# A change to a kernel

A Trainium2 kernel in raw Bass. Each change is traced through the code before it is run; then its result is given, and at the end why.

## The inputs

From the reference program:

~~~python
D_MODEL = 1024
BATCH = 1
SEQ = 256
DEPTH = 2
PLE_DIM = 256
SC_WIDTH = 512
SC_CONV = 3
GLA_HEADS = 4
GLA_DK = 64
GLA_DV = 128
GLA_GATE_RANK = 16
GLA_TAU = 16.0
GLA_CHUNK = 64
MLA_HEADS = 4
MLA_NOPE = 128
MLA_ROPE = 64
MLA_V = 128
MLA_Q_RANK = 256
MLA_KV_RANK = 128
ROPE_THETA = 10000.0
Q_BLOCK = 128
N_GROUPS = 8
EXPERTS_PER_GROUP = 8
N_EXPERTS = N_GROUPS * EXPERTS_PER_GROUP
TOP_K = 2
EXPERT_HIDDEN = 256
MOE_BLOCK = 128
DN_ALPHA = (2 * DEPTH) ** 0.25
DN_BETA = (8 * DEPTH) ** -0.25
LN_EPS = 1e-5
RMS_EPS = 1e-6
GLA_QK = GLA_HEADS * GLA_DK
GLA_VW = GLA_HEADS * GLA_DV
MLA_QK = MLA_NOPE + MLA_ROPE
MLA_VW = MLA_HEADS * MLA_V
IN_SPLIT_SIZES = (SC_WIDTH, SC_WIDTH, SC_WIDTH,
                  GLA_QK, GLA_QK, GLA_VW, GLA_GATE_RANK, GLA_VW,
                  MLA_Q_RANK, MLA_KV_RANK, MLA_ROPE,
                  D_MODEL, D_MODEL, D_MODEL)
BR_WIDTH = SC_WIDTH + GLA_VW + MLA_VW
kernel_name = "hybrid_conv_gla_mla_hmoe_deepnorm"
~~~

The reference program's inputs, by name, type and shape:

~~~text
x: float32 [1, 256, 1024]
p: float32 [2, 1, 256, 256]
positions: int32 [1, 256]
ln0_g: float32 [1024]
ln0_b: float32 [1024]
w_in: float32 [2, 1024, 6608]
w_conv: float32 [2, 3, 512]
w_gla_gate: float32 [2, 16, 256]
b_gla_gate: float32 [2, 256]
gla_norm_g: float32 [2, 128]
mla_q_norm_g: float32 [2, 256]
mla_kv_norm_g: float32 [2, 128]
w_uq: float32 [2, 256, 768]
w_ukv: float32 [2, 128, 1024]
w_br: float32 [2, 1536, 1024]
w_o: float32 [2, 1024, 1024]
ln1_g: float32 [2, 1024]
ln1_b: float32 [2, 1024]
w_grp: float32 [2, 1024, 8]
b_grp: float32 [2, 8]
w_exp: float32 [2, 1024, 8, 8]
b_exp: float32 [2, 8, 8]
w_gate: float32 [2, 64, 1024, 256]
w_up: float32 [2, 64, 1024, 256]
w_down: float32 [2, 64, 256, 1024]
ln2_g: float32 [2, 1024]
ln2_b: float32 [2, 1024]
w_ple_gate: float32 [2, 1024, 1024]
b_ple_gate: float32 [2, 1024]
w_ple_up: float32 [2, 256, 1024]
ln3_g: float32 [2, 1024]
ln3_b: float32 [2, 1024]
~~~

## The kernel

This version passes the check below. Parts that the changes do not touch are left out, as marked.

~~~python
from contextlib import ExitStack
import numpy as np
import concourse.bass as bass
from concourse import mybir
F32 = mybir.dt.float32
I32 = mybir.dt.int32
U32 = mybir.dt.uint32
ALU = mybir.AluOpType
ACT = mybir.ActivationFunctionType
AX = mybir.AxisListType
D, SEQ, DEPTH, PLE = 1024, 256, 2, 256
T, K = SEQ // 128, D // 128
SC, GH, DK, DV, LR, CH = 512, 4, 64, 128, 16, 64
TAU = 16.0
MH, NOPE, ROPE, MV, QR, KVR = 4, 128, 64, 128, 256, 128
# ... lines 16 to 28 left out
RING = 12
SLOT = 2048
GROUPS = NE // 4
OVER = 16
ALLG = GROUPS + OVER // 4
ROUND = 2
JOBS = ["xT0_lo", "xT0_hi", "xT1_lo", "xT1_hi", "lat", "gr", "gqk", "vecT", "glr", "z", "latT", "krT", "gv", "qn",
        "qr", "kn", "vv", "ktT", "ab", "qrT", "AT", "sc0", "kv0", "kv2", "sc1", "ac", "ax", "pT0", "pT1", "glao",
        "yc"]
# ... lines 38 to 48 stand in the diff
assert len(JOBS) % 4 == 0
JOBS_OF = [len([j for j in JOBS[p::4] if j != "none"]) for p in range(4)]
# ... lines 51 to 58 stand in the diff
TAIL = ["p", "pup", "pgw0", "pgw1", "pgw2", "pgw3", "bple", "ln2", "ln3"]
TAIL0 = MOE0 + MOE_UNITS
PER_LAYER = TAIL0 + len(TAIL)
OVERG = OVER // 4
MID = GROUPS // 2
SIG, MERGED, EARLY, LATE, XSLOT = RING + 1, RING, RING + 2, RING + 8, RING + 9
SLOTS = RING + 10
def plan():
    order, last, landings, over_landings, layers = list(range(RING)), {}, {}, {}, []
# ... lines 68 to 75 stand in the diff
            slots += gate[s % 2] + up[s % 2] + down[s % 2]
        slots += [r[0], r[1], r[2], r[3], r[6], r[7], r[8], r[9], r[10]]
        prev, land, over = [], [], []
        for i in range(RING, SLOTS):
            last[i] = None
        for q, slot in enumerate(slots):
            prev.append(last.get(slot))
            last[slot] = 1 + L * PER_LAYER + q
            table = over_landings if MOE0 + 12 * MID <= q < MOE0 + 12 * (MID + OVERG) else landings
            table[slot] = table.get(slot, 0) + 1
            land.append(landings.get(slot, 0))
            over.append(over_landings.get(slot, 0))
# ... lines 88 to 91 left out
PLAN = plan()
SMALL_LOADS = 17
IDLE = {"first LayerNorm": 3, "first x": 1, "first xT": 1, "second tile": 1, "second x": 2, "router": 1, "first P": 1, "second LayerNorm": 6}
ROUND_LINKS, OVER_LINKS, TABLE_LINKS = 0, 0, 15
PAIRS = (MID - 2) // 2
def build(nc, a):
    ctx = ExitStack()
    with ctx:
        def sb(name, shape, dt=F32):
            return ctx.enter_context(nc.sbuf_tensor(name, shape, dt))
        def sem(name):
            return ctx.enter_context(nc.semaphore(name))
        ring = sb("ring", [128, RING, SLOT])
        x = sb("x", [128, T, D])
        xT = sb("xT", [128, K, SEQ])
        ident = sb("ident", [128, 128])
# ... lines 108 to 134 left out
        S = sb("scratch", [128, NS])
        used = [0]
        def area(n):
            o = used[0]
            used[0] += n
            assert used[0] <= NS, used[0]
            return o
        def v2(o, *dims):
            n = int(np.prod(dims))
            ap = S[:, o:o + n]
            if len(dims) == 1:
                return ap
            if len(dims) == 2:
                return ap.rearrange("p (a b) -> p a b", a=dims[0])
# ... lines 149 to 156 stand in the diff
        bcum = v2(oM + 2048, 2, SEQ)
        E3 = v2(oM + 2560, 2, SEQ)
        ktF = v2(oM + 3072, 2, SEQ)
        ke = v2(oM + 3584, 2, SEQ)
# ... lines 161 to 186 stand in the diff
        oQ = area(1024)
        qnT = v2(oQ, MH, SEQ)
        ycT = v2(oQ, MH, SEQ)
        oK = area(1024)
        knT = v2(oK, MH, SEQ)
        ybT = v2(oK, GH, SEQ)
        inv = v2(oK + 128, ROPE // 2)
        posf = v2(oK + 512, T)
        posi = v2(oK + 520, T).bitcast(I32)
# ... lines 196 to 201 stand in the diff
        Pw = [v2(area(256), T, 128) for _ in range(2)]
        NR = 4 * (ALLG + 1)
        rankx = v2(area(T * NR), T, NR)
        wx = v2(area(T * NR), T, NR)
        nov = v2(area(NE), NE)
        cum = v2(area(NE), NE)
        ov = v2(area(4 * OVER), 4, OVER)
        cnt = v2(area(NE), NE)
        assert used[0] <= slot0
        xgT = pads[:, 0:1024].rearrange("p (k n) -> p k n", k=K)
# ... lines 212 to 229 left out
        full = [sem(f"job_full{p}") for p in range(4)]
        free = [sem(f"job_free{p}") for p in range(4)]
        landed = [sem(f"landed{i}") for i in range(SLOTS)]
        over_landed = [sem(f"over_landed{i}") for i in range(SLOTS)]
        ring_free = sem("ring_free")
        x_ready = sem("x_ready")
        small = sem("small_loads")
        pre = [sem("first_x0"), sem("first_x1")]
        pre_pos, pre_vec = sem("first_positions"), sem("first_vec")
        x_begun = sem("x_begun")
        ln0_full, lnT_ready, xfinal = sem("ln0_full"), sem("lnT_ready"), sem("x_final")
        wgg_zero = sem("wgg_zero")
        inv_ready, pads_zero = sem("inv_ready"), sem("pads_zero")
        consts, ident_ready = sem("consts"), sem("ident_ready")
        dve_chain, act_chain = sem("dve_chain"), sem("act_chain")
        pool_chain = sem("pool_chain")
        ev = {n: sem(n) for n in (
            "lat_squares lat_normed kr_ready zabs_ready lnz_ready "
            "bcum_ready exps_ready gla_in_ready ktF_ready qr_ready "
            "ya_ready max0_ready exp0_ready "
# ... lines 250 to 255 stand in the diff
        h_full, silu_ready, h_ready = sem("h_full"), sem("silu_ready"), sem("h_ready")
        ht_full, ht_ready = sem("ht_full"), sem("ht_ready")
        y_full, y_ready, y_high = sem("y_full"), sem("y_ready"), sem("y_high")
        combined = sem("combined")
        out_done = sem("out_done")
        passed = sem("waits_passed")
        power_in, power_out = sem("power_in"), sem("power_out")
        eps_added, gained = sem("eps_added"), sem("gained")
        weights_ready = sem("weights_ready")
        def bank(p, i=0):
            return 2 * (p % 4) + i
        def job(name):
            n = JOBS.index(name)
            return n % 4, len([j for j in JOBS[n % 4:n:4] if j != "none"])
        def pair(name):
            p = job(name)[0]
            return ps[:, 2 * p:2 * p + 2, :].rearrange("p a b -> p (a b)")
        def half(name, i):
            return ps[:, 2 * job(name)[0] + i, :]
        def wait_full(eng, name, L):
            p, i = job(name)
            eng.wait_ge(full[p], L * JOBS_OF[p] + (i + 1))
# ... lines 278 to 280 left out
        def wait_read(eng, name, L):
            p, i = job(name)
            eng.wait_ge(free[p], L * JOBS_OF[p] + (i + 2))
        def unit_pos(name):
            return UNITS.index(name) if name in UNITS else TAIL0 + TAIL.index(name)
# ... lines 286 to 292 left out
        def unit(name, L):
            return slot_ap(PLAN[L]["slots"][unit_pos(name)])
        def wait_unit(eng, name, L):
            q = unit_pos(name)
            eng.wait_ge(landed[PLAN[L]["slots"][q]], 16 * PLAN[L]["land"][q])
# ... lines 298 to 302 left out
        def once(eng, name, L):
            eng.wait_ge(ev[name], L + 1)
        def alone(eng):
            eng.sem_inc(passed, 1)
# ... lines 307 to 309 left out
            def link(self, ins):
                self.c += 1
                ins.then_inc(self.s, 1)
                self.eng.wait_ge(self.s, self.base + self.c)
        def xT_turn(L, rnd, t):
            return 6 * L + 2 * rnd + t + 1
        def power(L, what, t=0):
# ... lines 317 to 320 left out
        def _(sp):
            def issue(q, L, src, dst):
                wait_slot(q, L)
                sp.dma_start(dst, src).then_inc(landed[PLAN[L]["slots"][q]], 16)
            def wait_slot(q, L):
                slot, prev = PLAN[L]["slots"][q], PLAN[L]["prev"][q]
                if prev is not None:
                    sp.wait_ge(ring_free, prev + 1)
                elif slot == XSLOT:
# ... lines 330 to 340 stand in the diff
            def rows_unit(q, L, w, r0, nk, c0, nc_):
                dst = slot_ap(PLAN[L]["slots"][q])[:, 0:nk * nc_].rearrange("p (k n) -> p k n", k=nk)
                issue(q, L, w_rows(w, L, r0, nk, c0, nc_), dst)
            def small_loads(L):
                sp.wait_ge(x_ready, 6 * L + 1)
                sp.dma_start(wlr[:, :, :], a["w_in"][L:L + 1, :, C_LR:C_LR + LR]
# ... lines 347 to 365 left out
            for L in range(DEPTH):
                for q, name in enumerate(UNITS):
                    if q == 4:
                        if L == 0:
                            sp.dma_start(slot_ap(PLAN[0]["carried"]), a["ln0"].rearrange("g d -> (g d)").unsqueeze(0)
                                         .to_broadcast([128, 2 * D])).then_inc(landed[PLAN[0]["carried"]], 16)
# ... lines 372 to 390 left out
                def load(q, n, experts, arrived, step=None, skipped=0):
                    slot, w = PLAN[L]["slots"][q + n], (a["w_gate"], a["w_up"], a["w_down"])[n // 4]
                    if skipped:
                        sp.wait_ge(ring_free, PLAN[L]["prev"][q + n] + 1 - skipped)
                    elif step is None:
                        wait_slot(q + n, L)
                    else:
                        sp.wait_ge(ring_free, step + (PLAN[L]["prev"][q + n] + 1))
                    alone(sp)
                    src = w[bass.ds(experts[n % 4], 1), :, :]
                    src = src.rearrange("e (p k) n -> p (e k n)", k=K) if n < 8 else \
                        src.rearrange("e (p c) n -> p (e c n)", c=2)
                    sp.dma_start(slot_ap(slot), src).then_inc(arrived[slot], 16)
# ... lines 404 to 436 left out
                with sp.Else():
                    load_part(MID, GATE_UP, None, 12 * OVERG)
                    load_part(MID - 1, DOWN_HI)
                    sp.sem_inc(ring_free, 12 * OVERG)
                    for q in range(MOE0 + 12 * MID, MOE0 + 12 * (MID + OVERG)):
                        sp.sem_inc(over_landed[PLAN[L]["slots"][q]], 16)
# ... lines 443 to 468 left out
        def _(pool):
            for sm in (*free, x_ready):
                pool.sem_inc(sm, 1)
# ... lines 472 to 477 left out
            pool.memset(ident[:, :], 0.0).then_inc(pool_chain, 1)
# ... lines 479 to 490 left out
            def rsqrt(out, ms, eps, n):
                pool.tensor_scalar(out, ms, eps, None, ALU.add).then_inc(eps_added, 1)
                pool.wait_ge(eps_added, n)
                pool.tensor_tensor(out, out, minus_half[:, 0:out.shape[1]], ALU.pow).then_inc(power_out, 1)
            def gain_and_bias_of_second_tile(L):
                v = unit("ln1", L).rearrange("p (g d) -> p g d", g=2)
                wait_unit(pool, "ln1", L)
                for part in ("lo", "hi"):
                    wait_full(pool, f"x1T1_{part}", L)
                pool.tensor_tensor(x[:, 1, :], x[:, 1, :], v[:, 0, :], ALU.mult).then_inc(gained, 1)
                pool.wait_ge(gained, L + 1)
                pool.tensor_tensor(x[:, 1, :], x[:, 1, :], v[:, 1, :], ALU.add).then_inc(xfinal, 1)
# ... lines 503 to 534 left out
        def _(pe):
            mm = pe.matmul
            def start_job(name, L):
                wait_free(pe, name, L)
            def end_job(name, ins):
                ins.then_inc(full[job(name)[0]], 1)
            def fm(name, units, L, nk=K, rhs=None, m_of=None):
                for un in units:
                    wait_unit(pe, un, L)
                start_job(name, L)
                per = nk // len(units)
                w = [unit(un, L).rearrange("p (k n) -> p k n", k=per) for un in units]
                out = pair(name)
                for m in range(4):
                    for k in range(nk):
                        ins = mm(out[:, m * SEQ:m * SEQ + SEQ], w[k // per][:, k % per, m * 128:m * 128 + 128],
                                 rhs[:, k, :], start=(k == 0), stop=(k == nk - 1))
                        if m == 0 and k == 0:
                            flush(ins)
                end_job(name, ins)
                pe_release(len(units))
            def tm_tile(name, units, L, ncols, t):
                if t == 0:
                    for un in units:
                        wait_unit(pe, un, L)
# ... lines 560 to 573 left out
            def pe_release(n):
                pending[0] += n
            def flush(ins):
                if pending[0]:
                    ins.then_inc(ring_free, pending[0])
                    pending[0] = 0
# ... lines 580 to 582 left out
            def transposes_of_x(prefix, rnd, L, t):
                for n, part in enumerate(("lo", "hi")):
                    name = f"{prefix}{t}_{part}"
                    start_job(name, L)
                    if n == 0:
                        pe.wait_ge(x_ready, xT_turn(L, rnd, t) + 1)
                    for kk in range(4):
                        k = 4 * n + kk
                        ins = pe.transpose(half(name, 0)[:, kk * 128:kk * 128 + 128],
                                           x[:, t, k * 128:k * 128 + 128], ident[:, :])
                        if kk == 0:
                            flush(ins)
                    end_job(name, ins)
            def wait_xT(prefix, L, t):
                for part in ("lo", "hi"):
                    wait_read(pe, f"{prefix}{t}_{part}", L)
            def tm_quarter(name, unit_names, lhsT, L, t, n, between=None):
                start_job(name, L)
                for k in range(K):
                    if (t, n) == (0, 0) and k % 2 == 0:
                        wait_unit(pe, unit_names[k // 2], L)
                    w = unit(unit_names[k // 2], L).rearrange("p (k n) -> p k n", k=2)
                    ins = mm(half(name, 0), lhsT[:, k, 128 * t:128 * t + 128], w[:, k % 2, n * 512:n * 512 + 512],
                             start=(k == 0), stop=(k == K - 1))
                    if k == 0:
                        flush(ins)
                    if between is not None and k == K // 2 - 1:
                        between()
                end_job(name, ins)
# ... lines 612 to 614 left out
            pe.transpose(ps[:, 6, 0:16], ln0rows, ident[0:16, 0:16]).then_inc(ln0_full, 1)
# ... lines 616 to 619 left out
            for L in range(DEPTH):
                wait_xT("xT", L, 0)
# ... lines 622 to 625 left out
                wait_xT("xT", L, 1)
# ... lines 627 to 669 left out
                first = True
                for h in range(MH):
                    for k in range(2):
                        ins = mm(pair("qn")[:, h * SEQ:h * SEQ + SEQ], wuq[:, k, h, 0:NOPE], cqT[:, k, :],
                                 start=(k == 0), stop=(k == 1))
                        if first:
                            flush(ins)
                            first = False
# ... lines 678 to 736 left out
                wait_read(pe, "ktT", L)
# ... lines 738 to 767 left out
                for t in range(T):
                    for h in range(GH):
                        o = half("glao", t)[:, h * 128:h * 128 + 128]
                        ins = mm(o, ATm[:, t, h, :], vg[:, t, h * 128:h * 128 + 128], start=True, stop=True,
                                 skip_group_check=True)
# ... lines 773 to 782 left out
                start_job("yc", L)
                for h in range(MH):
                    o = h * SEQ
                    ins = mm(pair("yc")[:, o:o + SEQ], vm[:, 0, h * 128:h * 128 + 128], pT0[:, h, :],
                             start=True, stop=True, skip_group_check=True)
                    if h == 0:
                        flush(ins)
                    ins = mm(pair("yc")[:, o + 128:o + 256], vm[:, 1, h * 128:h * 128 + 128], pT1[:, h, :],
                             start=False, stop=True, skip_group_check=True)
                end_job("yc", ins)
                def yb_transposes():
                    wait_read(pe, "glao", L)
                    start_job("ybT", L)
                    for h in range(GH):
                        for t in range(T):
                            o = h * SEQ + t * 128
                            ins = pe.transpose(pair("ybT")[:, o:o + 128], rs[:, t, h, :], ident[:, :])
# ... lines 800 to 832 stand in the diff
                    start_job(f"logit{t}", L)
                    for k in range(K):
                        ins = mm(half(f"logit{t}", 0)[:, 0:NLG], xT[:, k, 128 * t:128 * t + 128], wr[:, k, :],
                                 start=(k == 0), stop=(k == K - 1))
                        if k == 0:
                            flush(ins)
                    end_job(f"logit{t}", ins)
                def begin_acc(t):
                    start_job(f"acc{t}", L)
                    pe.wait_ge(xfinal, xT_turn(L, 1, t))
                    for n in range(2):
                        ins = mm(half(f"acc{t}", n), alpha_ident, x[:, t, 512 * n:512 * n + 512],
                                 start=True, stop=True, skip_group_check=True)
                        if n == 0:
                            flush(ins)
                    return ins
                once(pe, "alpha_ready", L)
                begin_acc(0)
                logits(0)
                transposes_of_x("x1T", 1, L, 1)
# ... lines 853 to 871 left out
                def slot_of(s, n, arrived, count, step):
                    q = MOE0 + 12 * s + n
                    turn = 16 * PLAN[L][count][q]
                    slot = PLAN[L]["slots"][q]
                    pe.wait_ge(arrived[slot], turn if isinstance(step, int) else step * (16 if n < 10 else 32) + turn)
# ... lines 877 to 887 left out
                def gate_up(s, arrived, count, step=0, first=False, between=None):
                    for i in range(2):
                        w = [slot_of(s, 4 * i + j, arrived, count, step).rearrange("p (k n) -> p k n", k=K)
                             for j in range(4)]
                        for k in range(K):
                            for j in range(4):
# ... lines 894 to 896 left out
                                if i == 0 and k == 0 and j == 0 and not first:
                                    ins.then_inc(ring_free, 1)
                                if i == 1 and k == K - 1 and j == 2:
                                    ins.then_inc(ring_free, 3)
                        if i == 0:
                            ins.then_inc(ring_free, 4)
# ... lines 903 to 905 left out
                def hidden_transposes(c):
                    pe.wait_ge(h_ready, c)
                    for cc in range(2):
                        ins = pe.transpose(ps[:, 3, 128 * cc:128 * cc + 128], hperm[:, cc, :], ident[:, :])
                        if cc == 0:
                            ins.then_inc(ring_free, 1)
# ... lines 912 to 918 left out
                def down(s, arrived, count, step=0):
                    w = [slot_of(s, 8 + j, arrived, count, step).rearrange("p (c n) -> p c n", c=2) for j in range(4)]
                    for n in range(2):
                        for cc in range(2):
                            for j in range(4):
                                ins = mm(ps[32 * j:32 * j + 32, n, :], hT[:, cc, 32 * j:32 * j + 32],
                                         w[j][:, cc, n * 512:n * 512 + 512], start=(cc == 0), stop=(cc == 1))
                                if n == 1 and cc == 1 and j == 2:
                                    ins.then_inc(ring_free, 3)
                    ins.then_inc(y_full, 1)
                def combine(c, alone_behind=False, ends=False):
# ... lines 930 to 932 left out
                    for t in range(T):
                        for n in range(2):
                            ins = mm(half(f"acc{t}", n), PwT[:, 128 * t:128 * t + 128],
                                     ysb[:, n * 512:n * 512 + 512], start=False, stop=True, skip_group_check=True)
                            if alone_behind and t == 0 and n == 0:
                                ins.then_inc(ring_free, 1)
# ... lines 939 to 997 left out
                with pe.Else():
                    pe.drain()
                    for sm in (gathered, pwt_full, h_full, ht_full, y_full, combined):
                        pe.sem_inc(sm, OVERG)
# ... lines 1002 to 1031 left out
        def _(act):
            ch = Chain(act, act_chain)
            link = ch.link
            def done(name, ins):
                ins.then_inc(free[job(name)[0]], 1)
            def copy_out(name, L, dst, src):
                wait_full(act, name, L)
                done(name, act.copy(dst, src))
            for t in range(T):
                act.dma_start(x[:, t, :], a["x"][0, 128 * t:128 * t + 128, :]).then_inc(pre[t], 16)
            act.sem_inc(x_begun, 1)
# ... lines 1043 to 1060 left out
            for L in range(DEPTH):
# ... lines 1062 to 1098 left out
                copy_out("gv", L, vg.rearrange("p a n -> p (a n)"), pair("gv"))
                copy_out("qn", L, qnT.rearrange("p a n -> p (a n)"), pair("qn"))
                copy_out("kn", L, knT.rearrange("p a n -> p (a n)"), pair("kn"))
                copy_out("ab", L, yaT.rearrange("p a n -> p (a n)"), pair("ab"))
                copy_out("qrT", L, qrT.rearrange("p a n -> p (a n)"), pair("qrT")[:, 0:512])
                for t, sct in ((0, sc0), (1, sc1)):
                    once(act, f"max{t}_ready", L)
                    for h in range(MH):
                        ins = act.activation(sct[:, h, :], sct[:, h, :], ACT.Exp, scale=SCALE,
                                             bias=st[:, 24 + 4 * t + h:25 + 4 * t + h],
                                             accum_out=st[:, 32 + 4 * t + h:33 + 4 * t + h])
                    ins.then_inc(ev[f"exp{t}_ready"], 1)
                copy_out("ac", L, ac.rearrange("p a n -> p (a n)"), pair("ac"))
                copy_out("pT0", L, pT0.rearrange("p a n -> p (a n)"), pair("pT0"))
                copy_out("pT1", L, pT1.rearrange("p a n -> p (a n)"), pair("pT1")[:, 0:512])
                wait_full(act, "glao", L)
# ... lines 1115 to 1139 stand in the diff
                    act.wait_ge(xfinal, xT_turn(L, 1, t))
                    return act.copy(xT[:, :, 128 * t:128 * t + 128], x[:, t, :].rearrange("p (q k) -> p k q", k=K))
                xT_low("x1T", L, 1, vecT[:, 17:33])
                permuted(0)
                permuted(1).then_inc(ev["xp_ready"], 1)
                once(act, "gmax_ready", L)
# ... lines 1146 to 1149 left out
                once(act, "dtop_ready", L)
# ... lines 1151 to 1185 left out
                with act.Else():
                    act.drain()
                    for sm in (xg_a, silu_ready, ht_ready, y_ready):
                        act.sem_inc(sm, OVERG)
                section(MID + OVERG)
                copy_out("pTr", L, pT.rearrange("p a n -> p (a n)"), pair("pTr")[:, 0:512])
                copy_out("pu0", L, pus[:, 0, :, :].rearrange("p t n -> p (t n)"), pair("pu0"))
                xT_low("x2T", L, 0, vecT[:, 33:49])
                copy_out("pu1", L, pus[:, 1, :, :].rearrange("p t n -> p (t n)"), pair("pu1"))
                xT_low("x2T", L, 1, vecT[:, 33:49])
                for t in range(T):
                    for n in range(2):
                        if (t, n) == (1, 1) and L + 1 < DEPTH:
                            xT_low("xT", L + 1, 0, lnT)
                        wait_read(act, f"pg{t}{n}", L)
                        act.activation(pgs[:, n, t, :], pgs[:, n, t, :], ACT.Sigmoid).then_inc(pgs_sig, 1)
        @block.vector
        def _(dve):
            ch = Chain(dve, dve_chain)
            link = ch.link
            def done(name, ins):
# ... lines 1207 to 1212 stand in the diff
                dve.bn_aggr(mv[:, t, :], st6[:, t, :, :]).then_inc(power_in, 1)
            def normalise_x(src, L, what, t):
                dve.wait_ge(power_out, power(L, what, t))
                dve.tensor_scalar(x[:, t, :], src[:, t, :], mv[:, t, 0:1], rstd[:, t:t + 1],
                                  ALU.subtract, ALU.mult).then_inc(x_ready, 1)
            def gain_and_bias(v, L, rnd, t):
                dve.wait_ge(x_ready, xT_turn(L, rnd, t) + 1)
                link(dve.tensor_tensor(x[:, t, :], x[:, t, :], v[:, 0, :], ALU.mult))
                dve.tensor_tensor(x[:, t, :], x[:, t, :], v[:, 1, :], ALU.add).then_inc(xfinal, 1)
                dve.wait_ge(xfinal, xT_turn(L, rnd, t))
            def rows(slot):
                return slot_ap(slot).rearrange("p (g d) -> p g d", g=2)
            def rows_of(name, L):
                return unit(name, L).rearrange("p (g d) -> p g d", g=2)
            def rows_ln3(L):
                return rows_of("ln3", L - 1) if L else rows(PLAN[0]["carried"])
            def xT_high(prefix, L, t, gb):
                name = f"{prefix}{t}_hi"
                wait_full(dve, name, L)
                for k in range(4, K):
# ... lines 1233 to 1266 left out
            for L in range(DEPTH):
# ... lines 1268 to 1346 left out
                wait_full(dve, "ktT", L)
                ins = dve.tensor_copy(kt.rearrange("p t i n -> p (t i n)"), pair("ktT")[:, 0:512])
# ... lines 1349 to 1355 left out
                def mask_and_max(t, name, sct, n):
                    wait_full(dve, name, L)
                    src = pair(name)[:, 0:MH * n].rearrange("p (h n) -> p h n", h=MH)
# ... lines 1359 to 1367 left out
                def normalise(t, sct, n):
# ... lines 1369 to 1372 left out
                    signal(f"soft{t}_ready", ins)
                wait_read(dve, "qrT", L)
                mask_and_max(0, "sc0", sc0, 128)
                kvp = [half("kv0", 0), half("kv0", 1), half("kv2", 0)]
                wait_full(dve, "kv0", L)
                link(dve.tensor_copy(St[:, 0, :, :].rearrange("p i n -> p (i n)"), kvp[0]))
                for c in (1, 2):
                    if c == 2:
                        wait_full(dve, "kv2", L)
                    for i in range(2):
                        ins = dve.scalar_tensor_tensor(St[:, c, i, :], St[:, c - 1, i, :],
                                                       E1[:, i, 64 * c + 63:64 * c + 64],
                                                       kvp[c][:, i * 256:i * 256 + 256], ALU.mult, ALU.add)
                    if c == 1:
                        done("kv0", ins)
                        wait_read(dve, "kv0", L)
                    else:
                        done("kv2", ins)
# ... lines 1391 to 1396 stand in the diff
                done("ax", ins)
                wait_read(dve, "ax", L)
                for i in range(4):
                    ins = dve.tensor_scalar(ac[:, i, :], u[:, i, 2:SEQ + 2], vecT[:, 8 + i:9 + i], None, ALU.mult)
                link(ins)
                for tap in (1, 0):
                    for i in range(4):
                        ins = dve.scalar_tensor_tensor(ac[:, i, :], u[:, i, tap:SEQ + tap],
                                                       vecT[:, 4 * tap + i:4 * tap + i + 1], ac[:, i, :],
                                                       ALU.mult, ALU.add)
# ... lines 1407 to 1412 stand in the diff
                dve.wait_ge(power_out, power(L, "o"))
                wait_full(dve, "glao", L)
                for t in range(T):
                    for h in range(GH):
                        ins = dve.scalar_tensor_tensor(rs[:, t, h, :], half("glao", t)[:, h * 128:h * 128 + 128],
# ... lines 1418 to 1440 stand in the diff
                    ins = dve.scalar_tensor_tensor(x[:, t, o], x[:, t, o], ALPHA, half(name, 0), ALU.mult, ALU.add)
                    done(name, ins)
                    wait_read(dve, name, L)
                    ln_stats(x, t, n)
                residual(0, 0)
                residual(0, 1)
# ... lines 1447 to 1449 left out
                xT_high("x1T", L, 0, vecT[:, 17:33])
# ... lines 1451 to 1455 left out
                xT_high("x1T", L, 1, vecT[:, 17:33])
                for t in range(T):
                    wait_full(dve, f"logit{t}", L)
                    done(f"logit{t}", dve.tensor_tensor(lg[:, t, :], half(f"logit{t}", 0)[:, 0:NLG], br[:, :], ALU.add))
# ... lines 1460 to 1626 left out
                with dve.Else():
                    dve.drain()
                    for sm, n in ((P_ready, 1), (weights_ready, 1), (xg_d, 1), (pwt_ready, 1), (y_high, 1), (h_ready, 1)):
                        dve.sem_inc(sm, n * OVERG)
                    dve.sem_inc(dve_chain, TABLE_LINKS)
                    dve.sem_inc(ev["table_ready"], 1)
# ... lines 1633 to 1641 left out
                for t in range(T):
# ... lines 1643 to 1647 left out
                    dve.sem_inc(free[job(f"acc{t}")[0]], 1)
# ... lines 1649 to 1704 left out
~~~

## The check

Each version is built for the chip and then run in the instruction-level simulator with its race detector on. The run must end, and the outputs must be finite and agree with the reference within bounds. A version can fail by a data race, a semaphore race, a deadlock, NaN or inf, wrong values, a read of memory that it has not written, or a refusal by the build. The simulator fills memory that was never written with NaN and refuses most reads of bytes that still belong to an earlier tile. The race detector takes semaphore waits and drains, with what follows from them, as order. Queue order serves between TensorE's matmuls and transposes, except in the row-tile case below; on another engine it does not order a compute instruction's write after an earlier compute instruction's read, whatever the distance. It also counts as data races, when nothing orders them, two engines on one PSUM bank and 32-partition quadrant, reads included; two matmuls from different row tiles of one tiling mode into one bank and quadrant; and two Pool instructions in which different Q7 cores both read or both write the same 16 partitions, the cores being counted from each operand's start partition. A wait on an engine's compute instruction covers its earlier compute instructions. Most reads of SBUF or PSUM bytes last written under another tensor's name are refused, padding included.

## Change 1, to the kernel above

~~~diff
--- before.py
+++ after.py
@@ -38,11 +38,10 @@
 BRANCHES = ("a", "c", "b")
 BROW = {"a": 0, "b": 1, "c": 2}
 for _b in BRANCHES:
-    for _h in range(2):
-        JOBS += [f"gate_{_b}{_h}", f"br_{_b}{_h}"]
-        if (_b, _h) == ("a", 0):
-            JOBS += ["ybT"]
-JOBS += ["wo00", "wo01", "wo10", "wo11", "x1T0_lo", "x1T0_hi", "none", "logit0", "x1T1_lo", "x1T1_hi", "none", "none",
+    JOBS += [f"gate_{_b}P", f"gate_{_b}Q", f"br_{_b}0", f"br_{_b}1"]
+    if _b == "a":
+        JOBS += ["ybT"]
+JOBS += ["mT0_lo", "mT0_hi", "mT1_lo", "mT1_hi", "wo00", "wo01", "wo10", "wo11", "x1T0_lo", "x1T0_hi", "none", "logit0", "x1T1_lo", "x1T1_hi", "none", "none",
          "logit1", "rank", "none", "none", "none", "none", "acc0", "acc1"]
 JOBS += ["pu0", "pTr", "x2T0_hi", "pu1", "pg00", "x2T0_lo", "x2T1_hi", "pg10", "none", "x2T1_lo", "pg11", "none",
          "none", "pg01", "none", "none"]
@@ -51,8 +50,7 @@
 UNITS = ["lat0", "lat1", "gr0", "gr1", "gqk0", "gqk1", "gv0", "gv1", "uq", "ukv", "ab0", "ab1", "ac0", "ac1",
          "ax0", "ax1"]
 for _b in BRANCHES:
-    for _h in range(2):
-        UNITS += [f"gate_{_b}{_h}0", f"gate_{_b}{_h}1", f"wbr_{_b}{_h}"]
+    UNITS += [f"gate_{_b}00", f"gate_{_b}10", f"gate_{_b}11", f"gate_{_b}01", f"wbr_{_b}0", f"wbr_{_b}1"]
 UNITS += ["wo_0", "wo_1", "wo_2", "wo_3", "ln1"]
 MOE0 = len(UNITS)
 MOE_UNITS = ALLG * 12
@@ -68,8 +66,8 @@
     last[order[-1]], landings[order[-1]] = 0, 1
     for L in range(DEPTH):
         r = [order[(MOE0 + i) % RING] for i in range(RING)]
-        gate = [[EARLY + j for j in range(4)], [r[6], LATE, r[7], r[8]]]
-        up = [[EARLY + 4, EARLY + 5, r[0], r[1]], [r[9], r[10], SIG, MERGED]]
+        gate = [[EARLY + j for j in range(4)], [r[6], LATE, SIG, MERGED]]
+        up = [[EARLY + 4, EARLY + 5, r[0], r[1]], [r[7], r[8], r[9], r[10]]]
         down = [r[2:6], [r[11], XSLOT, r[4], r[5]]]
         slots = [order[q % RING] for q in range(MOE0)]
         for s in range(ALLG):
@@ -149,8 +147,8 @@
             if len(dims) == 3:
                 return ap.rearrange("p (a b c) -> p a b c", a=dims[0], b=dims[1])
         oM = area(4096)
-        merged = v2(oM, K, SEQ)
-        sig = [v2(oM + 2048, 4, SEQ), v2(oM + 3072, 4, SEQ)]
+        merged = v2(oM, T, D)
+        sig = v2(oM + 2048, T, 2, 512)
         qk = v2(oM, 4, SEQ)
         zb = v2(oM + 1024, 2, SEQ)
         za = v2(oM + 1536, 2, SEQ)
@@ -161,26 +159,30 @@
         oE = area(1024)
         E1 = v2(oE, 2, SEQ)
         E2 = v2(oE + 512, 2, SEQ)
-        kt = v2(area(512), T, 2, 128)
+        oKt = area(512)
+        kt = v2(oKt, T, 2, 128)
         vg = v2(area(1024), T, 512)
         rs = v2(area(1024), T, GH, DV)
-        St = v2(area(1536), 3, 2, 256)
+        oSt = area(1536)
+        St = v2(oSt, 3, 2, 256)
         oL = area(896 + 512 + 256)
         lat = v2(oL, T, LAT)
         cqT = v2(oL + 896, 2, SEQ)
         ckvT = v2(oL + 896 + 512, SEQ)
         pT0 = v2(oL, MH, SEQ)
         pT1 = v2(oL + 1024, MH, 128)
-        krT = v2(area(512), 2, SEQ)
+        vm = v2(area(1024), T, 512)
+        oKr = area(512)
+        krT = v2(oKr, 2, SEQ)
         qrT = v2(area(512), 2, SEQ)
-        vm = v2(area(1024), T, 512)
         oS = area(1536)
         sc0 = v2(oS, MH, 128)
         sc1 = v2(oS + 512, MH, SEQ)
         qr = v2(oS, T, MH, ROPE)
         rope_tmp = [v2(oS + 512 + 256 * i, T, MH, ROPE // 2) for i in range(4)]
         yaT = v2(area(1024), 4, SEQ)
-        ac = v2(area(1024), 4, SEQ)
+        oAc = area(1024)
+        ac = v2(oAc, 4, SEQ)
         u = v2(area(4 * (SEQ + 2)), 4, SEQ + 2)
         slot0 = NS - 9 * SLOT
         assert used[0] == slot0 + 8 * SLOT
@@ -196,6 +198,9 @@
         ln0rows = S[0:16, oK:oK + 128]
         yT = {"a": yaT, "b": ybT, "c": ycT}
         junk = v2(oE, 8, 128)
+        junk_o = v2(oSt, 8, 128)
+        xs = [v2(oE + 512 * i, 4, 128) for i in range(2)] + [v2(oKt + 512 * i, 4, 128) for i in range(2)]
+        ws = {b: [v2(o, SLOT) for o in ((oM, oM + 2048, oL) if b == "a" else (oAc, oKr, oL))] for b in BRANCHES}
         glrT = za[:, 0, :]
         gmask_f = qk[:, 0, 0:128]
         used[0] = 0
@@ -250,6 +255,10 @@
             "soft0_ready max1_ready exp1_ready soft1_ready o_squares "
             "xp_ready gmax_ready gexp_ready dtop_ready etop_ready asg_ready over_ready table_ready "
             "alpha_ready acc_begun cs_ready ang_ready").split()}
+        ws_ready, xs_ready = sem("weight_sums"), sem("x_sums")
+        product_full, product_read = sem("product_full"), sem("product_read")
+        sig_ready = sem("sig_ready")
+        gate_summed, merged_ready = sem("gate_summed"), sem("merged_ready")
         sig_used, pgs_sig = sem("sig_used"), sem("ple_sigmoid")
         P_ready, gathered, xg_a, xg_d = sem("P_ready"), sem("gathered"), sem("xg_by_act"), sem("xg_by_dve")
         pwt_full, pwt_ready = sem("pwt_full"), sem("pwt_ready")
@@ -330,11 +339,11 @@
                     once(sp, "xp_ready", L)
                     once(sp, "acc_begun", L)
                 elif slot == SIG:
-                    sp.wait_ge(sig_used, 4 * L + 4)
+                    sp.wait_ge(sig_used, 6 * L + 6)
                 elif slot == MERGED:
-                    sp.wait_ge(ring_free, 1 + L * PER_LAYER + unit_pos("wo_3") + 1)
+                    wait_full(sp, "mT1_hi", L)
                 elif slot >= RING:
-                    reader = unit_pos("wbr_b1" if slot == LATE else "gate_c11")
+                    reader = unit_pos("wbr_b1" if slot == LATE else f"gate_{BRANCHES[-1]}01")
                     sp.wait_ge(ring_free, 1 + L * PER_LAYER + reader + 1)
             def w_rows(w, L, r0, nk, c0, nc_):
                 return w[L:L + 1, r0:r0 + 128 * nk, c0:c0 + nc_].rearrange("l (k p) n -> p (l k) n", p=128)
@@ -800,33 +809,90 @@
                             if h == 0 and t == 0:
                                 flush(ins)
                     end_job("ybT", ins)
-                for b in BRANCHES:
-                    for h in range(2):
-                        fm(f"gate_{b}{h}", (f"gate_{b}{h}0", f"gate_{b}{h}1"), L, rhs=xT)
-                        if h == 0 and b == "a":
-                            once(pe, "ya_ready", L)
-                        elif h == 0:
-                            wait_read(pe, {"b": "ybT", "c": "yc"}[b], L)
-                        name, un = f"br_{b}{h}", f"wbr_{b}{h}"
-                        wait_unit(pe, un, L)
+                def product(out, lhsT, rhs, more=False, signal=True):
+                    for k in range(4):
+                        ins = mm(out, lhsT[:, k, :], rhs[:, k, :], start=(k == 0 and not more), stop=(k == 3),
+                                 skip_group_check=True)
+                        if k == 0:
+                            flush(ins)
+                    if signal:
+                        ins.then_inc(product_full, 1)
+                    return ins
+                def gate(n, b):
+                    g = 3 * L + n
+                    x11, x12 = xT[:, 0:4, 0:128], xT[:, 4:8, 0:128]
+                    x22 = xT[:, 4:8, 128:256]
+                    w11, w21, w22 = (unit(f"gate_{b}{i}", L).rearrange("p (k n) -> p k n", k=4) for i in ("00", "01", "11"))
+                    t1, t2, t4 = (t_.rearrange("p (k n) -> p k n", k=4) for t_ in ws[b])
+                    t3 = unit(f"gate_{b}10", L).rearrange("p (k n) -> p k n", k=4)
+                    wait_unit(pe, f"gate_{b}00", L)
+                    start_job(f"gate_{b}P", L)
+                    product(half(f"gate_{b}P", 0), x11, w11)
+                    pe.wait_ge(xs_ready, 2 * L + 1)
+                    pe.wait_ge(ws_ready, 4 * g + 2)
+                    product(half(f"gate_{b}P", 1), xs[1], t2)
+                    start_job(f"gate_{b}Q", L)
+                    product(half(f"gate_{b}Q", 0), xs[0], t1)
+                    pe.wait_ge(xs_ready, 2 * L + 2)
+                    pe.wait_ge(ws_ready, 4 * g + 3)
+                    product(half(f"gate_{b}Q", 1), xs[2], t3)
+                    wait_unit(pe, f"gate_{b}01", L)
+                    pe.wait_ge(product_read, 3 * g + 1)
+                    end_job(f"gate_{b}P", product(half(f"gate_{b}P", 0), x12, w21, True, False))
+                    wait_unit(pe, f"gate_{b}11", L)
+                    pe.wait_ge(product_read, 3 * g + 2)
+                    product(half(f"gate_{b}Q", 0), xs[3], w22, True)
+                    pe.wait_ge(ws_ready, 4 * g + 4)
+                    pe.wait_ge(product_read, 3 * g + 3)
+                    end_job(f"gate_{b}Q", product(half(f"gate_{b}Q", 1), x22, t4, True, False))
+                    pe_release(4)
+                def branch(b, t, h):
+                    wait_unit(pe, f"wbr_{b}{h}", L)
+                    w = unit(f"wbr_{b}{h}", L).rearrange("p (k n) -> p k n", k=4)
+                    if h == 0:
+                        start_job(f"br_{b}{t}", L)
+                    for k in range(4):
+                        ins = mm(half(f"br_{b}{t}", h), yT[b][:, k, 128 * t:128 * t + 128], w[:, k, :],
+                                 start=(k == 0), stop=(k == 3))
+                        if k == 0:
+                            flush(ins)
+                    if h == 1:
+                        end_job(f"br_{b}{t}", ins)
+                def merged_transposes(t):
+                    pe.wait_ge(merged_ready, 2 * L + t + 1)
+                    for n, part in enumerate(("lo", "hi")):
+                        name = f"mT{t}_{part}"
                         start_job(name, L)
-                        w = unit(un, L).rearrange("p (k n) -> p k n", k=4)
-                        for m in range(4):
-                            for k in range(4):
-                                ins = mm(pair(name)[:, m * SEQ:m * SEQ + SEQ], w[:, k, m * 128:m * 128 + 128],
-                                         yT[b][:, k, :], start=(k == 0), stop=(k == 3))
-                                if m == 0 and k == 0:
-                                    flush(ins)
+                        for kk in range(4):
+                            k = 4 * n + kk
+                            ins = pe.transpose(half(name, 0)[:, kk * 128:kk * 128 + 128],
+                                               merged[:, t, k * 128:k * 128 + 128], ident[:, :])
+                            if kk == 0:
+                                flush(ins)
                         end_job(name, ins)
-                        pe_release(1)
-                        if h == 0 and b == "a":
-                            yb_transposes()
-                pe.wait_ge(sig_used, 4 * L + 3)
+                for n, b in enumerate(BRANCHES):
+                    gate(n, b)
+                    if b == "a":
+                        once(pe, "ya_ready", L)
+                    else:
+                        wait_read(pe, {"b": "ybT", "c": "yc"}[b], L)
+                    branch(b, 0, 0)
+                    branch(b, 0, 1)
+                    branch(b, 1, 0)
+                    if n == len(BRANCHES) - 1:
+                        merged_transposes(0)
+                    branch(b, 1, 1)
+                    pe_release(2)
+                    if b == "a":
+                        yb_transposes()
                 wo = [f"wo_{i}" for i in range(4)]
-                tm_quarter("wo00", wo, merged, L, 0, 0, lambda: pe.wait_ge(sig_used, 4 * L + 4))
-                tm_quarter("wo01", wo, merged, L, 0, 1)
-                tm_quarter("wo10", wo, merged, L, 1, 0)
-                tm_quarter("wo11", wo, merged, L, 1, 1, lambda: transposes_of_x("x1T", 1, L, 0))
+                wait_xT("mT", L, 0)
+                tm_quarter("wo00", wo, xT, L, 0, 0)
+                merged_transposes(1)
+                tm_quarter("wo01", wo, xT, L, 0, 1)
+                wait_xT("mT", L, 1)
+                tm_quarter("wo10", wo, xT, L, 1, 0)
+                tm_quarter("wo11", wo, xT, L, 1, 1, lambda: transposes_of_x("x1T", 1, L, 0))
                 pe_release(4)
                 def logits(t):
                     wait_xT("x1T", L, t)
@@ -1115,25 +1181,26 @@
                 for t in range(T):
                     for h in range(GH):
                         i = 40 + 4 * t + h
-                        ins = act.activation(junk[:, 4 * t + h, :], half("glao", t)[:, h * 128:h * 128 + 128], ACT.Square,
+                        ins = act.activation(junk_o[:, 4 * t + h, :], half("glao", t)[:, h * 128:h * 128 + 128], ACT.Square,
                                              scale=DV ** -0.5, accum_out=st[:, i:i + 1])
                 ins.then_inc(ev["o_squares"], 1)
                 copy_out("yc", L, ycT.rearrange("p a n -> p (a n)"), pair("yc"))
-                n = 0
-                once(act, "ya_ready", L)
-                for b in BRANCHES:
-                    for h in range(2):
-                        name = f"gate_{b}{h}"
-                        wait_full(act, name, L)
-                        if n in (2, 3):
-                            wait_read(act, f"br_{BRANCHES[0]}{n - 2}", L)
-                        elif n > 3:
-                            act.wait_ge(sig_used, 4 * L + (n - 3))
-                        done(name, act.activation(sig[n % 2].rearrange("p a n -> p (a n)"), pair(name), ACT.Sigmoid))
-                        if n == 0:
-                            copy_out("ybT", L, ybT.rearrange("p a n -> p (a n)"), pair("ybT"))
-                        n += 1
+                for n, b in enumerate(BRANCHES):
+                    wait_full(act, f"gate_{b}P", L)
+                    if L + n:
+                        act.wait_ge(sig_used, 6 * L + 2 * n)
+                    done(f"gate_{b}P", act.activation(sig[:, 0, 0, :], half(f"gate_{b}P", 0), ACT.Sigmoid))
+                    for i, (t, h) in enumerate(((1, 1), (0, 1), (1, 0))):
+                        act.wait_ge(gate_summed, 3 * (3 * L + n) + i + 1)
+                        ins = act.activation(sig[:, t, h, :], sig[:, t, h, :], ACT.Sigmoid)
+                        if i > 0:
+                            ins.then_inc(sig_ready, 1)
+                    if b == "a":
+                        copy_out("ybT", L, ybT.rearrange("p a n -> p (a n)"), pair("ybT"))
                 act.mul(alpha_ident, ident[:, :], ALPHA).then_inc(ev["alpha_ready"], 1)
+                for t in range(T):
+                    copy_out(f"mT{t}_lo", L, xT[:, 0:4, 128 * t:128 * t + 128],
+                             half(f"mT{t}_lo", 0).rearrange("p (k n) -> p k n", k=4))
                 xT_low("x1T", L, 0, vecT[:, 17:33])
                 def permuted(t):
                     wait_full(act, f"logit{t}", L)
@@ -1207,6 +1274,8 @@
                 ins.then_inc(free[job(name)[0]], 1)
             def signal(name, ins):
                 ins.then_inc(ev[name], 1)
+            def alone_inc(s_):
+                dve.sem_inc(s_, 1)
             def ln_stats(src, t, h):
                 link(dve.bn_stats(st6[:, t, h, :], src[:, t, 512 * h:512 * h + 512]))
             def moments(t):
@@ -1391,6 +1460,31 @@
                 normalise(0, sc0, 128)
                 mask_and_max(1, "sc1", sc1, SEQ)
                 normalise(1, sc1, SEQ)
+                def x_sums(first):
+                    x11, x12 = xT[:, 0:4, 0:128], xT[:, 4:8, 0:128]
+                    x21, x22 = xT[:, 0:4, 128:256], xT[:, 4:8, 128:256]
+                    if first:
+                        link(dve.tensor_tensor(xs[0], x21, x22, ALU.add))
+                        ins = dve.tensor_tensor(xs[1], xs[0], x11, ALU.subtract)
+                    else:
+                        dve.tensor_tensor(xs[2], x11, x21, ALU.subtract)
+                        ins = dve.tensor_tensor(xs[3], x12, xs[1], ALU.subtract)
+                    ins.then_inc(xs_ready, 1)
+                    dve.wait_ge(xs_ready, 2 * L + (1 if first else 2))
+                def weight_sum(n, b, i):
+                    g = 3 * L + n
+                    w11, w12, w21, w22 = (unit(f"gate_{b}{j}", L) for j in ("00", "10", "01", "11"))
+                    t1, t2, t4 = ws[b]
+                    out, in0, in1 = ((t1, w12, w11), (t2, w22, t1), (w12, w22, w12), (t4, w21, t2))[i]
+                    for j in (("00", "10"), ("11",), (), ("01",))[i]:
+                        wait_unit(dve, f"gate_{b}{j}", L)
+                    dve.tensor_tensor(out, in0, in1, ALU.subtract).then_inc(ws_ready, 1)
+                    dve.wait_ge(ws_ready, 4 * g + i + 1)
+                wait_read(dve, "ktT", L)
+                for i in range(3):
+                    if i == 1:
+                        x_sums(True)
+                    weight_sum(0, "a", i)
                 wait_read(dve, "ac", L)
                 wait_full(dve, "ax", L)
                 ins = dve.tensor_tensor(u[:, :, 2:SEQ + 2], ac, pair("ax").rearrange("p (a n) -> p a n", a=4), ALU.mult)
@@ -1407,6 +1501,8 @@
                     link(ins)
                 wait_read(dve, "ab", L)
                 signal("ya_ready", dve.tensor_tensor(yaT, yaT, ac, ALU.mult))
+                wait_full(dve, "glao", L)
+                x_sums(False)
                 wait_read(dve, "gr", L)
                 link(dve.tensor_tensor(rs.rearrange("p t h n -> p (t h) n"), rs.rearrange("p t h n -> p (t h) n"),
                                        gnorm[:, :].unsqueeze(1).to_broadcast([128, T * GH, DV]), ALU.mult))
@@ -1418,23 +1514,62 @@
                                                        st[:, 40 + 4 * t + h:41 + 4 * t + h], rs[:, t, h, :],
                                                        ALU.mult, ALU.mult)
                 done("glao", ins)
-                n = 0
-                for b in BRANCHES:
-                    for h in range(2):
-                        name = f"br_{b}{h}"
-                        wait_read(dve, f"gate_{b}{h}", L)
+                wait_full(dve, "yc", L)
+                weight_sum(0, "a", 3)
+                def read(n, i, ins):
+                    ins.then_inc(product_read, 1)
+                    dve.wait_ge(product_read, 3 * (3 * L + n) + i)
+                def summed(ins):
+                    ins.then_inc(gate_summed, 1)
+                def wait_product(n, i):
+                    dve.wait_ge(product_full, 5 * (3 * L + n) + i)
+                for n, b in enumerate(BRANCHES):
+                    pa, pb = half(f"gate_{b}P", 0), half(f"gate_{b}P", 1)
+                    pc, pd = half(f"gate_{b}Q", 0), half(f"gate_{b}Q", 1)
+                    u2, g11 = sig[:, 1, 0, :], sig[:, 1, 1, :]
+                    wait_product(n, 2 if b == "a" else 1)
+                    read(n, 1, dve.tensor_copy(u2, pa))
+                    wait_product(n, 2)
+                    link(dve.tensor_tensor(u2, u2, pb, ALU.add))
+                    wait_product(n, 3)
+                    read(n, 2, dve.tensor_tensor(g11, u2, pc, ALU.add))
+                    wait_product(n, 4)
+                    ins = dve.tensor_tensor(g11, g11, pd, ALU.add)
+                    read(n, 3, ins)
+                    alone_inc(gate_summed)
+                    if n + 1 < len(BRANCHES):
+                        weight_sum(n + 1, BRANCHES[n + 1], 0)
+                        weight_sum(n + 1, BRANCHES[n + 1], 1)
+                        weight_sum(n + 1, BRANCHES[n + 1], 2)
+                    wait_product(n, 5)
+                    summed(dve.tensor_tensor(sig[:, 0, 1, :], u2, pc, ALU.add))
+                    wait_full(dve, f"gate_{b}Q", L)
+                    ins = dve.tensor_tensor(u2, u2, pd, ALU.add)
+                    done(f"gate_{b}Q", ins)
+                    wait_read(dve, f"gate_{b}Q", L)
+                    alone_inc(gate_summed)
+                    if n + 1 < len(BRANCHES):
+                        weight_sum(n + 1, BRANCHES[n + 1], 3)
+                    for t in range(T):
+                        name = f"br_{b}{t}"
                         wait_full(dve, name, L)
-                        src = pair(name).rearrange("p (a n) -> p a n", a=4)
-                        dst = merged[:, 4 * h:4 * h + 4, :]
-                        if n < 2:
-                            done(name, dve.tensor_tensor(dst, sig[n % 2], src, ALU.mult))
-                        else:
-                            ins = dve.tensor_tensor(sig[n % 2], sig[n % 2], src, ALU.mult)
+                        dve.wait_ge(sig_ready, 2 * (3 * L + n) + t + 1)
+                        sg = sig[:, t, :, :].rearrange("p h n -> p (h n)")
+                        if n == 0:
+                            ins = dve.tensor_tensor(merged[:, t, :], sg, pair(name), ALU.mult)
                             done(name, ins)
                             wait_read(dve, name, L)
-                            dve.tensor_tensor(dst, dst, sig[n % 2], ALU.add).then_inc(sig_used, 1)
-                            dve.wait_ge(sig_used, 4 * L + (n - 1))
-                        n += 1
+                        else:
+                            ins = dve.tensor_tensor(sg, sg, pair(name), ALU.mult)
+                            done(name, ins)
+                            wait_read(dve, name, L)
+                            link(dve.tensor_tensor(merged[:, t, :], merged[:, t, :], sg, ALU.add))
+                        alone_inc(sig_used)
+                        if n == len(BRANCHES) - 1:
+                            alone_inc(merged_ready)
+                            wait_full(dve, f"mT{t}_hi", L)
+                            done(f"mT{t}_hi", dve.tensor_copy(xT[:, 4:8, 128 * t:128 * t + 128],
+                                                              half(f"mT{t}_hi", 0).rearrange("p (k n) -> p k n", k=4)))
                 def residual(t, n):
                     name, o = f"wo{t}{n}", slice(512 * n, 512 * n + 512)
                     wait_full(dve, name, L)
~~~

### Trace

1. Hunks in order.
   - JOBS: gate jobs become `gate_bP`/`gate_bQ`, `br_b{t}` is per token tile, and four `mT` jobs are added.
   - UNITS: gate units are ordered 00, 10, 11, 01, then both `wbr`.
   - plan: SIG and MERGED move into the odd `gate` list; r[7], r[8] move to `up`.
   - Scratch: `merged` and `sig` are token-major; `vm` moves before `krT`; `junk_o`, `xs`, `ws` alias old areas.
   - Semaphores: `ws_ready`, `xs_ready`, `product_full`, `product_read`, `sig_ready`, `gate_summed`, `merged_ready`.
   - SP: new waits for SIG, MERGED and the EARLY slots.
   - PE: seven products per gate, branch matmuls per tile, merged transposes.
   - ACT: sigmoids in `sig`, `mT*_lo` copies into `xT`.
   - DVE: `x_sums`, `weight_sum`, the gate sums, merging.

2. Jobs. The first list has 31 names, so `gate_aP` is index 31 (pair 3), `gate_aQ` 32 (0), `br_a0` 33 (1), `br_a1` 34 (2), `ybT` 35 (3). The b gate is 40 and 41, `mT` 44 to 47, `wo00` 48. The list grows by four, so later pairs keep their banks and the total of 84 divides by 4.

3. Arithmetic. With x split by tile and k-half, xs[0]=x21+x22, xs[1]=xs[0]-x11, xs[2]=x11-x21, xs[3]=x12-xs[1]; t1=w12-w11, t2=w22-t1, t3=w22-w12, t4=w21-t2. Bank P0 gets x11·w11, then x12·w21: C11. u2 = x11·w11 + xs1·t2. g11 = u2 + xs0·t1 + xs2·t3 = C22. After xs3·w22 joins Q0, `sig[:, 0, 1, :]` = u2 + pc = C12. After x22·t4 joins Q1, u2 + pd = C21. These are the right four blocks. `start=(k == 0 and not more)` keeps the written bits for the second round, and each first-round product has its own bank, so no start clears another's sum.

4. Do PE's second rounds collide with DVE reads? For g=0, product_full runs 1 (P0), 2 (P1), 3 (Q0), 4 (Q1), 5 (second Q0). PE waits `product_read` 1 before reusing P0, 2 before Q0, 3 before Q1. The bank of `pb` is freed by ACT's done on P0, but DVE's `pb` read precedes read 2, which PE awaits before any later job. No conflict.

5. Slots for weights. Gate units a are 16–19, c are 22–25, b are 28–31, which reuse a's slots. The release of four is flushed on the first branch matmul, after PE has awaited `ws_ready` 4g+4. The in-place t3 in unit 10 waits for units 10 and 11, and t1's read of w12 has completed by `dve.wait_ge(ws_ready, 4 * g + i + 1)`.

6. Aliases. Offsets: oM 0, oE 4096, kt 5120, vg 5632, St 7680, oL 9216, vm 10880, krT 11904, oS 12928, ac 15488 and u 16512 end at 17544; slot0 is therefore 1160. That list put krT at vm's end minus 512, so it needs checking in the next step.

7. Correction: oL holds 1664, so it spans 9216–10880, vm 10880–11904, krT 11904–12416, qrT 12416–12928, oS 12928–14464, yaT to 15488, ac to 16512, u to 17544. The figures stand. t2 at oKr covers krT, qrT, sc0 and half of sc1; t4 at oL covers lat through 384 columns of vm. `wait_full(dve, "yc", L)` precedes both writes, so the transposes and yc matmuls that read them are finished. xs[2], xs[3] over kt and vg wait for `glao`. Where the scaled GLA query lives is in left-out lines, so oM being dead for t1 and t2 is not decided here.

8. t2 of branch a overlaps `sig`. `wait_product(n, 2 if b == "a" else 1)` holds the write of u2 until PE's t2 product is complete; t4's DVE read is covered by its own ws_ready wait. That closes it. For later branches t1 and t2 are rewritten after product 4, and t4 after full Q.

9. ACT side. gate_summed 1 is (1,1), 2 is (0,1), 3 is (1,0), matching the tuple order. sig_ready 2g+1 follows sigmoids of (0,0) and (0,1); 2g+2 follows (1,0). `sig_used` is 2 per branch, 6 per layer, matching `6 * L + 2 * n` and `6 * L + 6`. The bare `alone_inc` increments each stand behind a completed wait.

10. DVE neighbours in the gate sums. Sequence: copy u2, wait on read 1; `link` on u2 += pb; g11 = u2 + pc, wait on read 2; g11 += pd, wait on read 3; then `summed(dve.tensor_tensor(sig[:, 0, 1, :], u2, pc, ALU.add))`, which reads u2; then `wait_full(dve, f"gate_{b}Q", L)`; then `ins = dve.tensor_tensor(u2, u2, pd, ALU.add)`, which writes u2. Is the earlier read of u2 ordered before that write?

11. `summed` only does `ins.then_inc(gate_summed, 1)`; DVE never waits on gate_summed. The intervening wait is on PE's last Q product. Its preconditions are product_read 3g+3, ws_ready 4g+4 and landed units. For n=0, product_read 3 comes from the g11 add, before `summed`; ws_ready 4 came before the loop. For n=1, ws_ready 8 came in iteration 0; for n=2, ws_ready 12 in iteration 1. ACT's wait on gate_summed leads to no increment that PE needs for full Q. So nothing leads from completion of `summed` to the write of u2.

12. Does DVE queue order close it? By the check's terms queue order serves only TensorE; on another engine it does not order a write after an earlier read. The Trainium skill's vector page says a next op that is not held starts earlier, and that the DRAIN does not make same-engine dependences safe. `wait_read(dve, f"gate_{b}Q", L)` stands after the write, too late. The bytes are columns 3072–3583 of the scratch, in all three branches of both layers.

13. Remaining places. DVE's `mT*_hi` copies and ACT's low copies write `xT` after PE's gates and after `xs_ready` waits. MERGED waits for `mT1_hi`, after both transposes of merged; EARLY waits for unit b01, the fourth gate release. PE's `mT0` needs pairs 0 and 1, freed by the b sigmoid and the u2 sum; no waiting cycle shows.

14. Weighing: arithmetic, counts and banks hold, and no cycle was found. The uncovered write of u2 after the read in `summed` occurs on every schedule that the detector examines, first in branch a of layer 0. The forecast is a data race on that part of `sig`.

Verdict before the run: it fails with a data race (chance of passing: 9 in 100).

### Result

The version passed the check.

## Why change 1 passed

A near version failed with a data race:

~~~text
RaceCondition: Single-core race (core 0)
WRITE(scratch) without proper synchronization with prior op READ(scratch) which is PE instruction #322, but this WRITE is only synchronized with PE instructions through #319.
Prior Instruction I-2661 :  PE Matmult out=[dt.float32@ps_set+3584:[[4096, 128], [1, 512]]] in=[dt.float32@scratch_set+3072:[[19592, 128], [1, 512]], dt.float32@scratch_set+4864:[[19592, 128], [1, 128]]] start_tensor_calc=False stop_tensor_calc=False tile_size=(128, 128) tile_position=(0, 0) 
[cut]
~~~

From that version to this one:

~~~diff
--- before.py
+++ after.py
@@ -1528,5 +1528,5 @@
                     pc, pd = half(f"gate_{b}Q", 0), half(f"gate_{b}Q", 1)
                     u2, g11 = sig[:, 1, 0, :], sig[:, 1, 1, :]
-                    wait_product(n, 1)
+                    wait_product(n, 2 if b == "a" else 1)
                     read(n, 1, dve.tensor_copy(u2, pa))
                     wait_product(n, 2)
~~~

The easiest place to break is the first write of `u2` in branch a. There `ws` puts t2 at `oM + 2048`, columns 2048 to 4095 of the scratch, and `sig` has the same base, so `u2` is columns 3072 to 3583. The copy `read(n, 1, dve.tensor_copy(u2, pa))` takes its data from the first product only, but it overwrites a quarter of t2, which the second product `product(half(f"gate_{b}P", 1), xs[1], t2)` still reads.

The line `wait_product(n, 2 if b == "a" else 1)` holds the copy until that second product is complete. With `wait_product(n, 1)` the near version raced. Its message shows PE #322 reading scratch 3072 and 4864. Those are block k=2 of t2 and block k=2 of `xs[1]` (4608 + 256), with output in bank 7, the second half of `gate_aP`. The writer was synchronised only through #319, likely the last matmul of the first product. The writer is likely the copy; the cut message does not print it.

Branches c and b may wait for 1, because their t2 starts at `oKr`, away from `sig`. ACT's sigmoid on `sig[:, 0, 0, :]` is later still: it waits for `gate_aP` to be full.

The trace in hindsight. Steps 12 and 14 went wrong; steps 10 and 11 read the printed waits rightly, and step 8 had closed the real risk. They charged `ins = dve.tensor_tensor(u2, u2, pd, ALU.add)` with overtaking the read in `summed(...)`. Indeed no printed wait connects the two, and under the check's stated rule for engines other than TensorE that pair looks unordered, yet the run reported nothing. Step 14 took the report as all but certain. The writer also reads `u2` itself, which the line shows and no step weighed; that this hides the earlier read from the detector is only likely and not run.

Step 12 also leaned on the wrong hazard. The Trainium skill's vector page measures stale reads after a write; it gives no case of a later write overtaking an earlier read, and the TensorE page calls the Vector queue strict FIFO. That settles neither the check nor the chip.

Step 6's remark about `krT` was unfounded; its offsets, repeated in step 7, are right.

To carry over. When a new buffer aliases an operand of matmuls still in flight, check that the first write into it waits for the product that reads that operand, not merely for the product that supplies the data.
